# Hybrid block: mLSTM heads and gated depthwise convolution, residual output projection

A Trainium2 kernel in Tile, and a series of changes to it. Each change is traced through the code, then its result is given.

The kernel handles 2048 tokens in two halves of 1024. In each half, `unit` calls project the activations with weights split into high and low float32r parts, multiplying three pairs of high and low parts per step into the `gm` banks. Between steps, `ml_slot` issues gate stages from `gq` and mLSTM stages from `mlq`, and `pump` issues convolution and layernorm steps from `bgq` as credit allows. Both branches store to the DRAM tiles `mixs`, which the last loop multiplies by `wo`, adds to `x` and normalises. Semaphores are generated from each tile's accesses, and a tile waits for a slot of its tag until an earlier tile on it is released.

## The kernel

This version passes the check below.

~~~python
from collections import deque
from contextlib import ExitStack
import concourse.bass as bass
import concourse.tile as tile
from concourse import mybir
from concourse.bass import ds, ts
from concourse.masks import (
    make_identity,
    make_lower_triangular,
    make_upper_triangular,
)
from concourse._compat import with_exitstack
F32 = mybir.dt.float32
F32R = mybir.dt.float32r
AF = mybir.ActivationFunctionType
ALU = mybir.AluOpType
P = 128
D = 1024
SEQ = 2048
HT = 1024
NH = 4
HD = 256
L = 128
NCH = HT // L
NB = 8
CW = 31
EPS = 1e-6
BIG = 1e30
VW = HD + 2
V_NG, V_CB, V_LG, V_LB, V_MG, V_CW = 0, 8, 16, 24, 32, 40
NVEC = 40 + NB * CW
@with_exitstack
def hybrid_block_kernel(
    ctx: ExitStack,
    tc: tile.TileContext,
    x: bass.AP,
    xT: bass.AP,
    wu: bass.AP,
    wv0: bass.AP,
    wo: bass.AP,
    vecs: bass.AP,
    bg: bass.AP,
    fg: bass.AP,
    out: bass.AP,
):
    nc = tc.nc
    HP = 2000
    PUMP = 0.5
    WARM = 16
    def pool(name, bufs, **kw):
        return ctx.enter_context(tc.tile_pool(name=name, bufs=bufs, **kw))
    cp = pool("cp", 1)
    up = pool("up", 8)
    wp = pool("wp", 4)
    rp = pool("rp", 2)
    k4p = pool("k4p", 7)
    ozp = pool("ozp", 4)
    vp = pool("vp", 4)
    cvp = pool("cvp", 2)
    yp = pool("yp", 1)
    nmp = pool("nmp", 2)
    k2p = pool("k2p", 4)
    mlp = pool("mlp", 2)
    sp = pool("sp", 2)
    gp = pool("gp", 1)
    gm = pool("gm", 5, space=bass.MemoryType.PSUM)
    tp = pool("tp", 1, space=bass.MemoryType.PSUM)
    acc = pool("acc", 2, space=bass.MemoryType.PSUM)
    dr = pool("dr", 1, space=bass.MemoryType.DRAM)
    ones = cp.tile([P, P], F32, name="ones")
    nc.gpsimd.memset(ones, 1.0)
    wu_ = sp.tile([P, 1], F32, name="warm", bufs=1)
    nc.scalar.activation(wu_, ones[:, 0:1], AF.Sigmoid)
    wps = acc.tile([P, 512], F32, tag="acc", name="warm_ps")
    for i in range(WARM):
        nc.tensor.matmul(wps[:, :P], ones, ones, start=True, stop=True)
    ident = cp.tile([P, P], F32, name="ident")
    make_identity(nc, ident)
    invd = cp.tile([P, 1], F32, name="invd")
    nc.gpsimd.memset(invd, 1.0 / D)
    tri = cp.tile([P, P], F32, name="tri")
    make_upper_triangular(nc, tri, val=1.0, diag=True)
    maskb = cp.tile([P, P], F32, name="maskb")
    make_lower_triangular(nc, maskb, val=BIG, diag=False)
    nhalf = cp.tile([P, 8], F32, name="nhalf")
    nc.gpsimd.memset(nhalf, -0.5)
    epsc = cp.tile([P, 1], F32, name="epsc")
    nc.gpsimd.memset(epsc, EPS)
    econst = cp.tile([P, NCH], F32, name="econst")
    nc.gpsimd.memset(econst, 2.718281828459045)
    vec = cp.tile([P, NVEC], F32, name="vec")
    with tc.high_priority(offset=2 * HP):
        nc.sync.dma_start(vec[:, :V_CW], vecs[:, :V_CW])
    nc.sync.dma_start(vec[:, V_CW:], vecs[:, V_CW:])
    bgt = cp.tile([P, 8], F32, name="bgt")
    nc.sync.dma_start(bgt, bg[0].partition_broadcast(P))
    halo = cp.tile([P, NB, CW - 1], F32, name="halo")
    nc.gpsimd.memset(halo, 0.0)
    def col(base, i):
        return vec[:, base + i : base + i + 1]
    ysc = [dr.tile([P, NB, HT], F32, name=f"ysc{h}") for h in range(2)]
    zsc = [dr.tile([P, NB, HT], F32, name=f"zsc{h}") for h in range(2)]
    csc = [dr.tile([P, 2, VW], F32, name=f"csc{h}") for h in range(NH)]
    nsc = [dr.tile([NH, HT], F32, name=f"nsc{h}") for h in range(2)]
    mixs = [dr.tile([P, 16, 512], F32, name=f"mixs{b}") for b in range(4)]
    bgq = deque()
    credit = [0.0]
    def push(cost, fn):
        bgq.append((cost, fn))
    hold = [0]
    pin = [False]
    def in_turn(ins):
        if pin[0]:
            tc.keep_in_program_order(ins)
            pin[0] = False
    def pump(us):
        credit[0] += us
        if hold[0] > 0:
            hold[0] -= 1
            credit[0] = min(credit[0], 25.0)
            return
        while bgq and credit[0] > 0:
            cost, fn = bgq.popleft()
            fn()
            credit[0] -= cost
        if not bgq:
            credit[0] = min(credit[0], 0.0)
    def drain():
        while bgq:
            bgq.popleft()[1]()
        credit[0] = 0.0
    mlq = deque()
    gq = []
    def gate_step(everything=False):
        while gq:
            if gq[0][0] > 0 and not everything:
                gq[0][0] -= 1
                return
            try:
                gq[0][0] = next(gq[0][1]) - 1
            except StopIteration:
                gq.clear()
            if not everything:
                return
    def ml_slot():
        gate_step()
        if mlq:
            for fn in mlq.popleft():
                fn()
    def ml_drain():
        while mlq:
            ml_slot()
    def first_hand():
        return tc.high_priority(offset=HP)
    wsrc = []
    wtile = {}
    wstate = {"raw": 0, "prep": 0}
    raws = {}
    def w_load(j):
        ap, n = wsrc[j]
        r = rp.tile([P, 1056], F32, tag="raw", name=f"wr{j}")
        raws[j] = (r, n)
        if j > 0:
            with first_hand():
                nc.sync.dma_start(r[:, : 2 * n], ap)
    def w_first(half):
        r, n = raws[0]
        with first_hand():
            nc.sync.dma_start(r[:, half * n : (half + 1) * n], wsrc[0][0][:, 2 * half : 2 * half + 2, :])
    def w_prep(i):
        with first_hand():
            w_prep_(i)
    def w_prep_(i):
        r, n = raws[i // 2]
        s = r[:, (i % 2) * n : (i % 2 + 1) * n]
        hi = wp.tile([P, 528], F32R, tag="wh", name=f"wh{i}")
        lo = wp.tile([P, 528], F32R, tag="wl", name=f"wl{i}")
        nc.scalar.copy(hi[:, :n], s)
        nc.gpsimd.tensor_tensor(out=lo[:, :n], in0=s, in1=hi[:, :n].bitcast(F32), op=ALU.subtract)
        wtile[i] = (hi, lo)
    WAHEAD = 3
    def w_advance(i):
        while wstate["prep"] <= min(i + WAHEAD, 2 * len(wsrc) - 1):
            k = wstate["prep"]
            while wstate["raw"] <= min(k // 2 + 1, len(wsrc) - 1):
                w_load(wstate["raw"])
                wstate["raw"] += 1
            w_prep(k)
            wstate["prep"] += 1
    uh, ul = {}, {}
    rstd = {}
    sums = {}
    def u_rstd(hf):
        sm = sums[hf]
        rs = sp.tile([P, NCH], F32, tag="rs8", name=f"rs_{hf}")
        rb = cp.tile([P, HT], F32, tag="rb", name=f"rb_{hf}")
        for g in range(2):
            ps = acc.tile([P, 512], F32, tag="acc", name=f"us_{hf}_{g}")
            for i in range(4):
                o = g * 512 + i * P
                nc.tensor.matmul(ps[:, i : i + 1], sm[:, o : o + P], invd, start=True, stop=True)
            rg = rs[:, 4 * g : 4 * g + 4]
            nc.vector.tensor_scalar(out=rg, in0=ps[:, 0:4], scalar1=EPS, scalar2=None, op0=ALU.add)
            nc.gpsimd.tensor_tensor(out=rg, in0=rg, in1=nhalf[:, 0:4], op=ALU.pow)
            bc = bcast_cols(rg, 4, f"u{hf}_{g}")
            nc.scalar.copy(rb[:, g * 512 : (g + 1) * 512], bc[:, :512])
        rstd["c"], rstd["b"] = rs, rb
    def bcast_cols(cols, n, nm):
        ps = acc.tile([P, 512], F32, tag="acc", name=f"bc_{nm}")
        dg = k2p.tile([P, 4, P], F32, tag="k2", name=f"dg_{nm}")
        nc.vector.tensor_tensor(
            out=dg[:, :n], in0=ident.unsqueeze(1).broadcast_to([P, n, P]),
            in1=cols.unsqueeze(2).broadcast_to([P, n, P]), op=ALU.mult,
        )
        nc.tensor.matmul(ps[:, : n * P], ones, dg[:, :n].rearrange("p a b -> p (a b)"), start=True, stop=True)
        return ps
    def utiles(key):
        h_ = up.tile([P, 1024], F32R, tag="uh", name=f"uh_{key[0]}_{key[1]}")
        l_ = up.tile([P, 1024], F32R, tag="ul", name=f"ul_{key[0]}_{key[1]}")
        uh[key], ul[key] = h_, l_
        return h_, l_
    def split(key, src):
        h_, l_ = utiles(key)
        nc.scalar.copy(h_, src)
        nc.vector.tensor_tensor(out=l_, in0=src, in1=h_.bitcast(F32), op=ALU.subtract)
    def u_kc(hf, kc, parts=1):
        with first_hand():
            r = k4p.tile([P, HT], F32, tag="k4", name=f"xr_{hf}_{kc}")
            h_, l_ = utiles((f"u{hf}", kc))
            n = HT // parts
            for i in range(parts):
                nc.sync.dma_start(r[:, i * n : (i + 1) * n], xT[hf, kc][:, i * n : (i + 1) * n])
            for i in range(parts):
                sl = slice(i * n, (i + 1) * n)
                nc.scalar.activation(h_[:, sl], r[:, sl], AF.Identity, scale=col(V_NG, kc))
                nc.vector.scalar_tensor_tensor(
                    out=l_[:, sl], in0=r[:, sl], scalar=col(V_NG, kc), in1=h_[:, sl].bitcast(F32),
                    op0=ALU.mult, op1=ALU.subtract,
                )
        if kc == 0:
            sums[hf] = ozp.tile([P, HT], F32, tag="oz", name=f"sm_{hf}")
            nc.scalar.activation(sums[hf], r, AF.Square)
        else:
            nc.scalar.activation(r, r, AF.Square)
            nc.vector.tensor_tensor(out=sums[hf], in0=sums[hf], in1=r, op=ALU.add)
    mraw = {}
    def m_load(b, kp):
        r = cvp.tile([P, 1024], F32, tag="c", name=f"mr_{b}_{kp}")
        nc.sync.dma_start(r.rearrange("p (a t) -> p a t", a=2), mixs[b][:, 2 * kp : 2 * kp + 2, :])
        mraw[b, kp] = r
    def m_kc(b, kp):
        with first_hand():
            for j in range(kp, min(kp + 2, 8)):
                if (b, j) not in mraw:
                    m_load(b, j)
            split((f"m{b}", kp), mraw[b, kp])
    wpos = [0]
    def unit(kind, nk, kpt, ncol, opnd, evac, step_us=2.6, hook=None, toks=None, ntail=0):
        ps = [gm.tile([P, 512], F32, tag="gm", name=f"gm_{wpos[0]}_{i}") for i in range(4)]
        base = wpos[0]
        def products(kc, i):
            wh, wl = wtile[base + kc // kpt]
            o = (kc % kpt) * ncol
            ah, al = opnd(kc)
            first, last = kc == 0, kc == nk - 1
            for pi, (wt, at) in enumerate(((wh, ah), (wh, al), (wl, ah))):
                st, sp_ = first and pi == 0, last and pi == 2
                if kind == "fm":
                    cb, tb = i % 2, i // 2
                    nc.tensor.matmul(
                        ps[i], wt[:, o + cb * P : o + (cb + 1) * P], at[:, tb * 512 : (tb + 1) * 512],
                        start=st, stop=sp_,
                    )
                elif kind == "tm2":
                    for t2 in range(2):
                        t = 2 * i + t2
                        nc.tensor.matmul(
                            ps[i][:, t2 * 256 : (t2 + 1) * 256], at[:, t * P : (t + 1) * P],
                            wt[:, o : o + ncol],
                            start=st and t2 == 0, stop=sp_, skip_group_check=True,
                        )
                else:
                    t = toks[i]
                    nc.tensor.matmul(
                        ps[i][:, :ncol], at[:, t * P : (t + 1) * P], wt[:, o : o + ncol],
                        start=st, stop=sp_,
                    )
        tail = nk - ntail
        for kc in range(tail):
            w_advance(base + kc // kpt)
            if hook is not None:
                hook(kc)
            for i in range(4):
                products(kc, i)
            ml_slot()
            pump(step_us * PUMP)
        for kc in range(tail, nk):
            w_advance(base + kc // kpt)
        wpos[0] += nk // kpt
        for i in range(4):
            for kc in range(tail, nk):
                products(kc, i)
            if hook is not None:
                for kc in range(tail + i * ntail // 4, tail + (i + 1) * ntail // 4):
                    hook(kc)
            with first_hand():
                evac(i, ps[i])
            for _ in range(ntail // 4):
                ml_slot()
                pump(step_us * PUMP)
    q_t, k_t, v_t, oz_t = {}, {}, {}, {}
    gate = {}
    def ev_q(hf, h):
        def f(i, ps):
            cb, tb = i % 2, i // 2
            if cb == 0:
                q_t[h, tb] = k4p.tile([P, 2, 512], F32, tag="k4", name=f"q_{hf}_{h}_{tb}")
            nc.scalar.copy(q_t[h, tb][:, cb, :], ps)
        return f
    def ev_k(hf, h):
        def f(i, ps):
            cb, tb = i % 2, i // 2
            if cb == 0:
                k_t[h, tb] = k4p.tile([P, 2, 512], F32, tag="k4", name=f"k_{hf}_{h}_{tb}")
            nc.scalar.activation(k_t[h, tb][:, cb, :], ps, AF.Identity, scale=HD ** -0.5)
        return f
    def v_alloc(hf, h, i):
        v_t[h, i] = vp.tile([P, 2, 2, VW], F32R, tag="v", name=f"v_{hf}_{h}_{i}")
        vf = v_t[h, i].bitcast(F32)
        nc.gpsimd.memset(vf[:, :, :, HD:VW], 0.0)
        nc.gpsimd.memset(vf[:, 0, :, HD : HD + 1], 1.0)
    def v_split(v, j, ps, rc):
        nc.scalar.activation(v[:, 0, j, :HD], ps, AF.Identity, scale=rc)
        nc.vector.scalar_tensor_tensor(
            out=v[:, 1, j, :HD], in0=ps, scalar=rc, in1=v[:, 0, j, :HD].bitcast(F32),
            op0=ALU.mult, op1=ALU.subtract,
        )
    def ev_v(hf, h):
        def f(i, ps):
            v_alloc(hf, h, i)
            for j in range(2):
                v_split(
                    v_t[h, i], j, ps[:, j * HD : (j + 1) * HD], rstd["c"][:, 2 * i + j : 2 * i + j + 1]
                )
        return f
    def ev_v0(hf, g, gt):
        def f(i, ps):
            t = 4 * g + i
            if t % 2 == 0:
                v_alloc(hf, 0, t // 2)
            rc = rstd["c"][:, t : t + 1]
            v_split(v_t[0, t // 2], t % 2, ps[:, :HD], rc)
            nc.vector.scalar_tensor_tensor(
                out=gt[:, t, :], in0=ps[:, HD : HD + 8], scalar=rc, in1=bgt, op0=ALU.mult, op1=ALU.add
            )
        return f
    def ev_o(hf, h):
        def f(i, ps):
            oz_t[h, i] = ozp.tile([P, 2, 2, HD], F32, tag="oz", name=f"oz_{hf}_{h}_{i}")
            for j in range(2):
                nc.scalar.activation(
                    oz_t[h, i][:, 0, j], ps[:, j * HD : (j + 1) * HD], AF.Sigmoid,
                    scale=rstd["c"][:, 2 * i + j : 2 * i + j + 1],
                )
        return f
    def ev_z(hf, h):
        def f(i, ps):
            t = oz_t[h, i]
            for j in range(2):
                pv = ps[:, j * HD : (j + 1) * HD]
                rc = rstd["c"][:, 2 * i + j : 2 * i + j + 1]
                nc.scalar.activation(t[:, 1, j], pv, AF.Sigmoid, scale=rc)
                nc.vector.scalar_tensor_tensor(
                    out=t[:, 1, j], in0=pv, scalar=rc, in1=t[:, 1, j], op0=ALU.mult, op1=ALU.mult
                )
        return f
    def gates(hf, gt):
        n = NH * NCH
        def t32(nm, bufs=None):
            return gp.tile([P, NH, NCH], F32, name=f"{nm}{hf}", tag=nm, bufs=bufs)
        iv = gt[:, :, 0:4].rearrange("p c h -> p h c")
        fv = gt[:, :, 4:8].rearrange("p c h -> p h c")
        mn = t32("g_mn")
        nc.vector.tensor_scalar(out=mn, in0=fv, scalar1=0.0, scalar2=None, op0=ALU.min)
        na = t32("g_na")
        nc.vector.tensor_scalar(out=na, in0=fv, scalar1=0.0, scalar2=None, op0=ALU.max)
        nc.vector.tensor_tensor(out=na, in0=mn, in1=na, op=ALU.subtract)
        y = t32("g_y")
        for h in range(NH):
            nc.gpsimd.tensor_tensor(out=y[:, h], in0=econst, in1=na[:, h], op=ALU.pow)
        s = t32("g_s")
        nc.vector.tensor_scalar(out=s, in0=y, scalar1=2.0, scalar2=None, op0=ALU.add)
        nc.vector.reciprocal(s, s)
        nc.vector.tensor_tensor(out=s, in0=s, in1=y, op=ALU.mult)
        s2 = t32("g_s2")
        nc.vector.tensor_tensor(out=s2, in0=s, in1=s, op=ALU.mult)
        p = t32("g_p")
        nc.vector.tensor_scalar(out=p, in0=s2, scalar1=1.0 / 17, scalar2=None, op0=ALU.mult)
        for d in (15, 13, 11, 9, 7, 5, 3):
            nc.vector.scalar_tensor_tensor(out=p, in0=p, scalar=1.0 / d, in1=s2, op0=ALU.add, op1=ALU.mult)
        nc.vector.scalar_tensor_tensor(out=p, in0=p, scalar=1.0, in1=s, op0=ALU.add, op1=ALU.mult)
        lf = t32("g_lf")
        nc.vector.scalar_tensor_tensor(out=lf, in0=p, scalar=-2.0, in1=mn, op0=ALU.mult, op1=ALU.add)
        yield 5
        hold[0] = 0
        pin[0] = True
        ps = acc.tile([P, 512], F32, tag="acc", name=f"g_ps{hf}")
        nc.tensor.matmul(ps[:, :n], tri, lf.rearrange("p a b -> p (a b)"), start=True, stop=True)
        b = t32("g_b")
        nc.vector.tensor_copy(b, ps[:, :n].rearrange("p (a b) -> p a b", a=NH))
        a = t32("g_a", 2)
        nc.vector.tensor_tensor(out=a, in0=iv, in1=b, op=ALU.subtract)
        yield 2
        ps2 = acc.tile([P, 512], F32, tag="acc", name=f"g_ps2{hf}")
        nc.tensor.transpose(ps2[:n, 0:P], a.rearrange("p a b -> p (a b)"), ident)
        nc.tensor.transpose(ps2[:n, P : 2 * P], b.rearrange("p a b -> p (a b)"), ident)
        ab = gp.tile([n, 2 * P], F32, tag="g_ab", name=f"g_ab{hf}")
        nc.vector.tensor_copy(ab, ps2[:n, : 2 * P])
        cm = gp.tile([n, P], F32, tag="g_cm", name=f"g_cm{hf}")
        nc.vector.tensor_tensor_scan(
            out=cm, data0=ab[:, :P], data1=ab[:, :P], initial=-3e38, op0=ALU.max, op1=ALU.max
        )
        yield 3
        ps3 = acc.tile([P, 512], F32, tag="acc", name=f"g_ps3{hf}")
        nc.tensor.matmul(ps3[0:1, 0:n], cm[:, P - 1 : P], ident[:n, :n], start=True, stop=True)
        nc.tensor.matmul(ps3[0:1, n : 2 * n], ab[:, 2 * P - 1 : 2 * P], ident[:n, :n], start=True, stop=True)
        rw = gp.tile([1, 2, NH, NCH], F32, tag="g_rw", name=f"g_rw{hf}")
        nc.vector.tensor_copy(rw.rearrange("o a h c -> o (a h c)"), ps3[0:1, : 2 * n])
        mp = gp.tile([1, NH, NCH + 1], F32, tag="g_mp", name=f"g_mp{hf}", bufs=2)
        if hf == 0:
            nc.vector.memset(mp[:, :, 0:1], -BIG)
        else:
            nc.vector.tensor_copy(mp[:, :, 0:1], gate["mp"][:, :, NCH : NCH + 1])
        gate["mp"] = mp
        for h in range(NH):
            nc.vector.tensor_tensor_scan(
                out=mp[:, h, 1:], data0=rw[:, 0, h, :], data1=rw[:, 1, h, :],
                initial=mp[:, h, 0:1], op0=ALU.max, op1=ALU.add,
            )
        r2 = gp.tile([1, 2, NH, NCH], F32, tag="g_r2", name=f"g_r2{hf}")
        nc.vector.tensor_copy(r2[:, 0], mp[:, :, :NCH])
        nc.vector.tensor_tensor(out=r2[:, 1], in0=r2[:, 0], in1=rw[:, 0], op=ALU.max)
        r2f = r2.rearrange("o a h c -> o (a h c)")
        yield 5
        ps4 = acc.tile([P, 512], F32, tag="acc", name=f"g_ps4{hf}")
        nc.tensor.matmul(ps4[:, : 2 * n], ones[0:1, :], r2f, start=True, stop=True)
        nc.tensor.matmul(ps4[:n, P : P + 1], r2f[:, :n], ones[0:1, 0:1], start=True, stop=True)
        bc = gp.tile([P, 2, NH, NCH], F32, tag="g_bc", name=f"g_bc{hf}", bufs=2)
        nc.vector.tensor_copy(bc.rearrange("p a h c -> p (a h c)"), ps4[:, : 2 * n])
        mc = gp.tile([n, 1], F32, tag="g_mc", name=f"g_mc{hf}")
        nc.vector.tensor_copy(mc, ps4[:n, P : P + 1])
        nm = cm
        nc.vector.tensor_scalar(out=nm, in0=cm, scalar1=mc, scalar2=-1.0, op0=ALU.max, op1=ALU.mult)
        nc.sync.dma_start(nsc[hf].rearrange("h (c t) -> (h c) t", c=NCH), nm)
        yield 3
        ps5 = acc.tile([P, 512], F32, tag="acc", name=f"g_ps5{hf}")
        nc.tensor.transpose(ps5[:, :n], nm, ident[:n, :n])
        en = t32("g_en", 2)
        nc.vector.tensor_tensor(out=en, in0=ps5[:, :n].rearrange("p (a b) -> p a b", a=NH), in1=b, op=ALU.subtract)
        wa = t32("g_wa", 2)
        nc.vector.tensor_tensor(out=wa, in0=a, in1=bc[:, 1], op=ALU.subtract)
        so = t32("g_so", 2)
        nc.vector.tensor_tensor(out=so, in0=bc[:, 0], in1=bc[:, 1], op=ALU.subtract)
        for t in (en, wa, so):
            nc.scalar.activation(t, t, AF.Exp)
        rc = rstd["c"]
        ri = gp.tile([P, NCH], F32, name=f"g_ri{hf}", tag="g_ri")
        nc.vector.reciprocal(ri, rc)
        nc.vector.tensor_tensor(out=en, in0=en, in1=ri.unsqueeze(1).broadcast_to([P, NH, NCH]), op=ALU.mult)
        nc.vector.tensor_tensor(out=wa, in0=wa, in1=rc.unsqueeze(1).broadcast_to([P, NH, NCH]), op=ALU.mult)
        gate["rc"] = rc
        gate["a"], gate["en"], gate["wa"], gate["so"], gate["bc"] = a, en, wa, so, bc
    def mlstm(hf, h):
        ml_drain()
        gate_step(True)
        a, en, wa, so, bc, rc = (gate[k] for k in ("a", "en", "wa", "so", "bc", "rc"))
        cs = mlp.tile([P, 2, VW], F32, tag="cs", name=f"cs_{hf}_{h}")
        if hf == 1:
            nc.sync.dma_start(cs, csc[h])
        SP, STG = 3, (0, 2, 3, 4)
        slots = [[] for _ in range(SP * (NCH - 1) + STG[3] + 1)]
        dec = {}
        def decay(tb):
            def f():
                nm = nmp.tile([P, 4, P], F32, tag="nm", name=f"nm_{hf}_{h}_{tb}")
                nc.sync.dma_start(
                    nm.rearrange("p c t -> p (c t)"),
                    nsc[hf][h, tb * 512 : (tb + 1) * 512].partition_broadcast(P),
                )
                ee = nmp.tile([P, 4, P], F32, tag="nm", name=f"ee_{hf}_{h}_{tb}")
                nc.gpsimd.tensor_tensor(
                    out=ee, in0=nm, in1=maskb.unsqueeze(1).broadcast_to([P, 4, P]), op=ALU.subtract
                )
                dec[tb] = (nm, ee)
            return f
        chl = {}
        def halves(f, shape, tag, nm_, bufs=1):
            hi = mlp.tile([P, *shape], F32R, tag=tag + "h", name=f"{tag}h_{nm_}", bufs=bufs)
            lo = mlp.tile([P, *shape], F32R, tag=tag + "l", name=f"{tag}l_{nm_}", bufs=bufs)
            nc.scalar.copy(hi, f)
            nc.vector.tensor_tensor(out=lo, in0=f, in1=hi.bitcast(F32), op=ALU.subtract)
            return hi, lo
        def state_split(d, nm_):
            chl[d] = halves(cs[:, d], [VW], f"c{d}", nm_)
        def products3(ps, a2, b2, start, stop):
            (ah, al), (bh, bl) = a2, b2
            for i, (x_, y_) in enumerate(((ah, bh), (ah, bl), (al, bh))):
                nc.tensor.matmul(ps, x_, y_, start=start and i == 0, stop=stop and i == 2)
        if hf == 1:
            for d in range(2):
                state_split(d, f"{hf}_{h}_i")
        def chunk(c):
            tb, cc = c // 4, c % 4
            q, k = q_t[h, tb], k_t[h, tb]
            nm_ = f"{hf}_{h}_{c}"
            first = hf == 0 and c == 0
            sl = slice(cc * P, (cc + 1) * P)
            last = hf == 1 and c == NCH - 1
            v = [v_t[h, c // 2][:, i, c % 2, :] for i in range(2)]
            sg = oz_t[h, c // 2][:, 0, c % 2, :]
            sz = oz_t[h, c // 2][:, 1, c % 2, :]
            t = {}
            def s0():
                nm, ee = dec[tb]
                tc.keep_in_program_order(
                    nc.scalar.activation(ee[:, cc], ee[:, cc], AF.Exp, bias=a[:, h, c : c + 1])
                )
                sk = tp.tile([P, 512], F32, tag="tp", name=f"sk_{nm_}")
                for d in range(2):
                    nc.tensor.matmul(sk[:, :P], k[:, d, sl], q[:, d, sl], start=d == 0, stop=d == 1)
                if not last:
                    for d in range(2):
                        nc.tensor.transpose(sk[:, (d + 1) * P : (d + 2) * P], k[:, d, sl], ident)
                w = mlp.tile([P, P], F32, tag="w", name=f"w_{nm_}", bufs=1)
                nc.vector.scalar_tensor_tensor(
                    out=w, in0=sk[:, :P], scalar=rc[:, c : c + 1], in1=ee[:, cc], op0=ALU.mult, op1=ALU.mult
                )
                if not last:
                    kw = mlp.tile([P, 2, HD], F32R, tag="kw", name=f"kw_{nm_}")
                    wac = wa[:, h, c : c + 1]
                    nc.scalar.activation(kw[:, 0], sk[:, P : P + HD], AF.Identity, scale=wac)
                    nc.vector.scalar_tensor_tensor(
                        out=kw[:, 1], in0=sk[:, P : P + HD], scalar=wac, in1=kw[:, 0].bitcast(F32),
                        op0=ALU.mult, op1=ALU.subtract,
                    )
                    t["kw"] = kw
                t["w"] = halves(w, [P], "ws", nm_)
                if not first:
                    tc.keep_in_program_order(
                        nc.scalar.activation(nm[:, cc], nm[:, cc], AF.Exp, bias=bc[:, 0, h, c : c + 1])
                    )
                    qs = mlp.tile([P, 2, P], F32, tag="qs", name=f"qs_{nm_}", bufs=1)
                    nc.vector.tensor_tensor(
                        out=qs, in0=q[:, :, sl], in1=nm[:, cc : cc + 1, :].broadcast_to([P, 2, P]), op=ALU.mult
                    )
                    t["qs"] = halves(qs, [2, P], "qss", nm_)
            def state(d):
                if last:
                    return
                kv = acc.tile([P, 512], F32, tag="acc", name=f"kv_{nm_}_{d}")
                sd = slice(d * P, (d + 1) * P)
                kw = t["kw"]
                products3(kv[:, :VW], (kw[:, 0, sd], kw[:, 1, sd]), v, True, True)
                if first:
                    nc.vector.tensor_copy(cs[:, d], kv[:, :VW])
                else:
                    nc.vector.scalar_tensor_tensor(
                        out=cs[:, d], in0=cs[:, d], scalar=so[:, h, c : c + 1],
                        in1=kv[:, :VW], op0=ALU.mult, op1=ALU.add,
                    )
                if c == NCH - 1:
                    if d == 1:
                        nc.sync.dma_start(csc[h], cs)
                else:
                    state_split(d, nm_)
            def s1():
                num = acc.tile([P, 512], F32, tag="acc", name=f"num_{nm_}")
                products3(num[:, :VW], t["w"], v, True, first)
                if not first:
                    qh, ql = t["qs"]
                    for d in range(2):
                        products3(num[:, :VW], (qh[:, d], ql[:, d]), chl[d], False, d == 1)
                state(0)
                dn = sp.tile([P, 1], F32, tag="dn", name=f"dn_{nm_}")
                dc = num[:, HD : HD + 1]
                nc.vector.tensor_scalar(
                    out=dn, in0=dc, scalar1=-1.0, scalar2=en[:, h, c : c + 1], op0=ALU.mult, op1=ALU.max
                )
                nc.vector.tensor_tensor(out=dn, in0=dn, in1=dc, op=ALU.max)
                nc.vector.reciprocal(dn, dn)
                hm = mlp.tile([P, HD + 1], F32, tag="hm", name=f"hm_{nm_}")
                nc.gpsimd.memset(hm[:, HD:], EPS ** 0.5 * HD ** 0.5)
                nc.vector.scalar_tensor_tensor(
                    out=hm[:, :HD], in0=num[:, :HD], scalar=dn, in1=sg, op0=ALU.mult, op1=ALU.mult
                )
                sq = mlp.tile([P, HD + 1], mybir.dt.bfloat16, tag="sq", name=f"sq_{nm_}", bufs=1)
                ss = sp.tile([P, 1], F32, tag="ss", name=f"ss_{nm_}")
                nc.scalar.activation(sq, hm, AF.Square, scale=HD ** -0.5, accum_out=ss)
                nc.gpsimd.tensor_tensor(out=ss, in0=ss, in1=nhalf[:, 0:1], op=ALU.pow)
                t["hm"], t["ss"] = hm, ss
            def s2():
                state(1)
                hm = t["hm"][:, :HD]
                nc.vector.scalar_tensor_tensor(
                    out=hm, in0=hm, scalar=t["ss"], in1=sz, op0=ALU.mult, op1=ALU.mult
                )
            def s3():
                hm = t["hm"]
                mt = tp.tile([P, 512], F32, tag="tp", name=f"mt_{nm_}")
                for d in range(2):
                    nc.tensor.transpose(mt[:, d * P : (d + 1) * P], hm[:, d * P : (d + 1) * P], ident)
                if cc % 2 == 0:
                    dec["mo"] = k2p.tile([P, 2, 256], F32, tag="k2", name=f"mo_{nm_}")
                mo = dec["mo"]
                for d in range(2):
                    nc.scalar.activation(
                        mo[:, d, (cc % 2) * P : (cc % 2 + 1) * P], mt[:, d * P : (d + 1) * P],
                        AF.Identity, scale=col(V_MG, 2 * h + d),
                    )
                if cc % 2 == 1:
                    nc.sync.dma_start(
                        mixs[2 * hf + tb][:, 2 * h : 2 * h + 2, (cc - 1) * P : (cc + 1) * P], mo
                    )
            for i, fn in enumerate((s0, s1, s2, s3)):
                slots[SP * c + STG[i]].insert(0, fn)
        for c in range(NCH):
            chunk(c)
        decay(0)()
        slots[SP * 2 + 1].append(decay(1))
        mlq.extend(slots)
    convs = deque()
    def ev_glu(hf, b):
        st = {}
        def f(i, ps):
            cb, tb = i % 2, i // 2
            if i == 0:
                while convs and bgq and len(convs) >= 2:
                    bgq.popleft()[1]()
                convs.append(b)
                c = cvp.tile([P, CW - 1 + HT], F32, tag="c", name=f"c_{hf}_{b}")
                st["c"] = c
                nc.gpsimd.tensor_copy(c[:, : CW - 1], halo[:, b, :])
            c = st["c"]
            sl = slice(CW - 1 + tb * 512, CW - 1 + (tb + 1) * 512)
            rbt = rstd["b"][:, tb * 512 : (tb + 1) * 512]
            if cb == 0:
                nc.vector.tensor_tensor(out=c[:, sl], in0=ps, in1=rbt, op=ALU.mult)
                return
            g = k2p.tile([P, 512], F32, tag="k2", name=f"g_{hf}_{b}_{tb}")
            nc.vector.tensor_tensor(out=g, in0=ps, in1=rbt, op=ALU.mult)
            nc.scalar.activation(g, g, AF.Sigmoid)
            nc.gpsimd.tensor_tensor(out=c[:, sl], in0=c[:, sl], in1=g, op=ALU.mult)
            if tb == 1:
                if hf == 0:
                    nc.gpsimd.tensor_copy(halo[:, b, :], c[:, HT:])
                conv(hf, b, c)
        return f
    def conv(hf, b, c):
        hold_ = {}
        NP = 1
        H2 = HT // NP
        def tap0():
            hold_["y"] = yp.tile([P, HT], F32, tag="y", name=f"y_{hf}_{b}")
            for i in range(NP):
                ins = nc.vector.tensor_scalar(
                    out=hold_["y"][:, i * H2 : (i + 1) * H2], in0=c[:, i * H2 : (i + 1) * H2],
                    scalar1=col(V_CW, b * CW), scalar2=col(V_CB, b), op0=ALU.mult, op1=ALU.add,
                )
                tc.keep_in_program_order(ins)
        def tap(j):
            def f():
                for i in range(NP):
                    y = hold_["y"][:, i * H2 : (i + 1) * H2]
                    tc.keep_in_program_order(nc.vector.scalar_tensor_tensor(
                        out=y, in0=c[:, j + i * H2 : j + (i + 1) * H2], scalar=col(V_CW, b * CW + j), in1=y,
                        op0=ALU.mult, op1=ALU.add,
                    ))
            return f
        def fin():
            y = hold_["y"]
            nc.sync.dma_start(ysc[hf][:, b, :], y)
            convs.popleft()
        push(0.6, tap0)
        for j in range(1, CW):
            push(1.15, tap(j))
        push(0.1, fin)
    def ev_zc(hf, j):
        def f(i, ps):
            cb, tb = i % 2, i // 2
            t = k2p.tile([P, 512], F32, tag="k2", name=f"zc_{hf}_{j}_{i}")
            nc.vector.tensor_tensor(out=t, in0=ps, in1=rstd["b"][:, tb * 512 : (tb + 1) * 512], op=ALU.mult)
            nc.scalar.activation(t, t, AF.Silu)
            nc.sync.dma_start(zsc[hf][:, 2 * j + cb, tb * 512 : (tb + 1) * 512], t)
        return f
    def layernorm(hf, blk):
        t0 = blk * 256
        nm_ = f"{hf}_{blk}"
        st = {}
        def load():
            st["y"] = []
            for g in range(2):
                t = k4p.tile([P, 4, 256], F32, tag="k4", name=f"ly_{nm_}_{g}")
                nc.sync.dma_start(t, ysc[hf][:, 4 * g : 4 * g + 4, t0 : t0 + 256])
                st["y"].append(t)
        def block_sum(y0, y1, q):
            nc.vector.tensor_tensor(out=q, in0=y0, in1=y1, op=ALU.add)
            nc.vector.tensor_tensor(out=q[:, 0:2], in0=q[:, 0:2], in1=q[:, 2:4], op=ALU.add)
            nc.vector.tensor_tensor(out=q[:, 0], in0=q[:, 0], in1=q[:, 1], op=ALU.add)
        def add_y():
            st["s"] = k4p.tile([P, 4, 256], F32, tag="k4", name=f"ls_{nm_}")
            block_sum(st["y"][0], st["y"][1], st["s"])
        def mean():
            ps = acc.tile([P, 512], F32, tag="acc", name=f"lm_{nm_}")
            nc.tensor.matmul(ps[:, :256], ones, st["s"][:, 0], start=True, stop=True)
            m = mlp.tile([P, 256], F32, tag="lnm", name=f"lnm_{nm_}", bufs=1)
            nc.scalar.mul(m, ps[:, :256], 1.0 / D)
            st["m"] = m
        def center(g):
            def f():
                y = st["y"][g]
                in_turn(nc.vector.tensor_tensor(
                    out=y, in0=y, in1=st["m"].unsqueeze(1).broadcast_to([P, 4, 256]), op=ALU.subtract
                ))
                q = k4p.tile([P, 4, 256], F32, tag="k4", name=f"lq_{nm_}_{g}")
                nc.scalar.activation(q, y, AF.Square)
                st["q", g] = q
            return f
        def add_sq():
            block_sum(st["q", 0], st["q", 1], st["q", 0])
        def var():
            q = st["q", 0]
            ps = acc.tile([P, 512], F32, tag="acc", name=f"lv_{nm_}")
            for i in range(2):
                nc.tensor.matmul(ps[:, i : i + 1], q[:, 0, i * P : (i + 1) * P], invd, start=True, stop=True)
            rs = sp.tile([P, 2], F32, tag="lrs", name=f"lrs_{nm_}")
            nc.vector.tensor_scalar(out=rs, in0=ps[:, 0:2], scalar1=EPS, scalar2=None, op0=ALU.add)
            nc.gpsimd.tensor_tensor(out=rs, in0=rs, in1=nhalf[:, 0:2], op=ALU.pow)
            bc = bcast_cols(rs, 2, f"l{nm_}")
            m = mlp.tile([P, 256], F32, tag="lnm", name=f"lnr_{nm_}", bufs=1)
            nc.scalar.copy(m, bc[:, :256])
            st["m"] = m
            st["z"] = []
            for g in range(2):
                t = k4p.tile([P, 4, 256], F32, tag="k4", name=f"lz_{nm_}_{g}")
                nc.sync.dma_start(t, zsc[hf][:, 4 * g : 4 * g + 4, t0 : t0 + 256])
                st["z"].append(t)
        def scale(g):
            def f():
                y = st["y"][g]
                nc.vector.tensor_tensor(
                    out=y, in0=y, in1=st["m"].unsqueeze(1).broadcast_to([P, 4, 256]), op=ALU.mult
                )
                for i in range(4):
                    b = 4 * g + i
                    nc.scalar.activation(y[:, i], y[:, i], AF.Silu, scale=col(V_LG, b), bias=col(V_LB, b))
            return f
        def fin(g):
            def f():
                y = st["y"][g]
                nc.vector.tensor_tensor(out=y, in0=y, in1=st["z"][g], op=ALU.mult)
                nc.sync.dma_start(
                    mixs[2 * hf + blk // 2][:, 8 + 4 * g : 12 + 4 * g, (blk % 2) * 256 : (blk % 2 + 1) * 256], y
                )
            return f
        push(0.1, load)
        push(2.1, add_y)
        push(0.1, mean)
        push(1.1, center(0))
        push(1.1, center(1))
        push(2.1, add_sq)
        push(0.6, var)
        push(1.1, scale(0))
        push(1.1, scale(1))
        push(1.1, fin(0))
        push(1.1, fin(1))
    WID = {}
    n = 0
    for b in range(NB):
        WID["g", b] = n
        n += 1
    for h in range(NH):
        for nm in ("o", "z", "q", "k") + (("v",) if h else ()):
            WID[nm, h] = n
            n += 1
    for j in range(4):
        WID["c", j] = n
        n += 1
    seq = []
    for hf in range(2):
        s = [("g", 0)]
        for h in range(NH):
            s += [("v", h)] + ([("g", 1)] if h == 0 else []) + [("o", h), ("z", h), ("q", h), ("k", h)]
            if h < 3:
                s += [("g", 2 * h + 2), ("g", 2 * h + 3)]
        s += [("c", j) for j in range(4)]
        seq.append(s)
        for u in s:
            if u == ("v", 0):
                for _ in range(2):
                    for g in range(2):
                        wsrc.append((wv0[g], 528))
            else:
                for g in range(2):
                    wsrc.append((wu[WID[u], g], 512))
    for b in range(4):
        for nn in range(2):
            for g in range(8):
                wsrc.append((wo[nn, g], 512))
    w_load(0)
    wstate["raw"] = 1
    w_first(0)
    w_prep(0)
    u_kc(0, 0, 2)
    w_first(1)
    w_prep(1)
    wstate["prep"] = 2
    for kc in range(1, 8):
        u_kc(0, kc)
        if kc == 3:
            w_load(1)
            wstate["raw"] = 2
            w_advance(0)
    u_rstd(0)
    for hf in range(2):
        gt = gp.tile([P, NCH, 8], F32, tag="g_gt", name=f"gt{hf}", bufs=2)
        key = f"u{hf}"
        def opnd(kc, key=key):
            return uh[key, kc], ul[key, kc]
        s = seq[hf]
        hold[0] = 10**6
        for ui, (nm, i) in enumerate(s):
            hook = None
            if ui == len(s) - 1:
                if hf == 0:
                    def hook(kc):
                        if kc >= 1:
                            u_kc(1, kc - 1)
                else:
                    def hook(kc):
                        if kc >= 1:
                            m_kc(0, kc - 1)
            if nm == "g":
                unit("fm", 8, 2, 256, opnd, ev_glu(hf, i), hook=hook)
            elif nm == "c":
                unit("fm", 8, 2, 256, opnd, ev_zc(hf, i), hook=hook)
            elif nm == "q":
                unit("fm", 8, 2, 256, opnd, ev_q(hf, i), hook=hook)
            elif nm == "k":
                unit("fm", 8, 2, 256, opnd, ev_k(hf, i), hook=hook)
                mlstm(hf, i)
            elif nm == "o":
                unit("tm2", 8, 2, 256, opnd, ev_o(hf, i), hook=hook)
            elif nm == "z":
                unit("tm2", 8, 2, 256, opnd, ev_z(hf, i), hook=hook)
            elif i > 0:
                unit("tm2", 8, 2, 256, opnd, ev_v(hf, i), hook=hook)
            else:
                for g in range(2):
                    unit("tm", 8, 2, 264, opnd, ev_v0(hf, g, gt), step_us=1.35, toks=[4 * g + i for i in range(4)])
                gq.append([0, gates(hf, gt)])
                gate_step()
        if hf == 0:
            u_kc(1, 7)
            u_rstd(1)
        else:
            m_kc(0, 7)
        if hf == 1:
            ml_drain()
            drain()
        for blk in range(4):
            layernorm(hf, blk)
    fgt = yp.tile([P, D], F32, tag="y", name="fgt")
    nc.sync.dma_start(fgt, fg[0].partition_broadcast(P))
    ht, fss = {}, {}
    def ev_out(b, nn):
        def f(i, ps):
            t = ht[b, i]
            hs = slice(nn * 512, (nn + 1) * 512)
            tail = b == 3
            nc.vector.tensor_tensor(out=t[:, hs], in0=ps, in1=t[:, hs], op=ALU.add)
            sq = k2p.tile([P, 512], F32, tag="k2", name=f"fsq_{b}_{i}_{nn}")
            ss = sp.tile([P, 1], F32, tag=f"fss{nn}", name=f"fss_{b}_{i}_{nn}", bufs=4)
            nc.scalar.activation(sq, t[:, hs], AF.Square, scale=D ** -0.5, accum_out=ss)
            if nn == 0:
                nc.gpsimd.tensor_tensor(out=ss, in0=ss, in1=epsc, op=ALU.add)
                fss[b, i] = ss
                if tail:
                    nc.vector.tensor_tensor(out=t[:, hs], in0=t[:, hs], in1=fgt[:, hs], op=ALU.mult)
                return
            nc.gpsimd.tensor_tensor(out=ss, in0=ss, in1=fss[b, i], op=ALU.add)
            nc.gpsimd.tensor_tensor(out=ss, in0=ss, in1=nhalf[:, 0:1], op=ALU.pow)
            t0 = b * 512 + i * P
            if tail:
                nc.vector.scalar_tensor_tensor(
                    out=t[:, hs], in0=t[:, hs], scalar=ss, in1=fgt[:, hs], op0=ALU.mult, op1=ALU.mult
                )
                nc.scalar.activation(t[:, :512], t[:, :512], AF.Identity, scale=ss)
                nc.sync.dma_start(out[0, t0 : t0 + P, hs], t[:, hs])
                nc.sync.dma_start(out[0, t0 : t0 + P, :512], t[:, :512])
                return
            nc.vector.scalar_tensor_tensor(out=t, in0=t, scalar=ss, in1=fgt, op0=ALU.mult, op1=ALU.mult)
            nc.sync.dma_start(out[0, t0 : t0 + P, :], t)
        return f
    for b in range(4):
        if b == 2:
            drain()
        for nn in range(2):
            hook = None
            if nn == 0:
                def hook(kc, b=b):
                    if kc >= 8 and kc % 2 == 0:
                        i = kc // 2 - 4
                        ht[b, i] = ozp.tile([P, D], F32, tag="oz", name=f"ht_{b}_{i}")
                        t0 = b * 512 + i * P
                        nc.sync.dma_start(ht[b, i], x[t0 : t0 + P, :])
            elif b < 3:
                def hook(kc, b=b):
                    if kc >= 2 and kc % 2 == 0:
                        m_kc(b + 1, kc // 2 - 1)
            def opnd(kc, b=b):
                h_, l_ = uh[f"m{b}", kc // 2], ul[f"m{b}", kc // 2]
                o = (kc % 2) * 512
                return h_[:, o : o + 512], l_[:, o : o + 512]
            unit("tm", 16, 1, 512, opnd, ev_out(b, nn), hook=hook, toks=[0, 1, 2, 3],
                 ntail=4 if (b, nn) == (3, 1) else 0)
        if b < 3:
            m_kc(b + 1, 7)
def kernel(x, norm_g, w_in, b_gates, mh_norm_g, conv_w, conv_b, conv_ln_g, conv_ln_b, w_out, final_norm_g):
    import numpy as np
    import concourse.bacc as _bacc
    import concourse.tile as _tile
    from concourse.bass_utils import run_bass_kernel_spmd as _run
    x = np.asarray(x)[0]
    w = np.asarray(w_in)[0]
    q0, k0, v0, o0, z0 = (i * 1024 for i in range(5))
    g0 = 5 * 1024
    a0 = g0 + 8
    s0, c0 = a0 + 1024, a0 + 2048
    def cols(idx):
        return w[:, idx].reshape(2, 4, P, len(idx)).transpose(0, 2, 1, 3)
    r = np.arange
    us = []
    for b in range(NB):
        us.append(cols(np.concatenate([a0 + b * 128 + r(128), s0 + b * 128 + r(128)])))
    for h in range(NH):
        for base in (o0, z0, q0, k0) + ((v0,) if h else ()):
            us.append(cols(base + h * 256 + r(256)))
    for j in range(4):
        us.append(cols(c0 + j * 256 + r(256)))
    wo = np.asarray(w_out)[0].reshape(8, 2, P, 2, 512).transpose(3, 0, 2, 1, 4)
    def fm(a):
        return np.asarray(a).reshape(8, P).T
    cw = np.asarray(conv_w)[0].reshape(CW, 8, P).transpose(2, 1, 0).reshape(P, NB * CW)
    arrays = {
        "x": x,
        "xT": x.T.reshape(8, P, 2, HT).transpose(2, 0, 1, 3),
        "wu": np.stack(us),
        "wv0": cols(np.concatenate([v0 + r(256), g0 + r(8)])),
        "wo": wo,
        "vecs": np.concatenate(
            [fm(norm_g[0]), fm(conv_b[0]), fm(conv_ln_g[0]), fm(conv_ln_b[0]), fm(mh_norm_g[0]), cw], axis=1
        ),
        "bg": np.asarray(b_gates).reshape(1, 8),
        "fg": np.asarray(final_norm_g).reshape(1, D),
    }
    arrays = {f"in_{k}": np.ascontiguousarray(v) for k, v in arrays.items()}
    nc = _bacc.Bacc("TRN2", target_bir_lowering=False, num_devices=1)
    args = [
        nc.dram_tensor(k, v.shape, mybir.dt.from_np(v.dtype), kind="ExternalInput").ap() for k, v in arrays.items()
    ]
    o = nc.dram_tensor("out_0", (1, SEQ, D), F32, kind="ExternalOutput").ap()
    with _tile.TileContext(nc, schedule_with_timeline_sim=True) as tc:
        hybrid_block_kernel(tc, *args, o)
    res = _run(nc, [arrays], core_ids=[0])
    return res.results[0]["out_0"]
~~~

## The check

Each version is built for the chip and then run in the instruction-level simulator with its race detector on. The run must end, and the outputs must be finite and agree with the reference within bounds. A version can fail by a data race (a PSUM bank conflict among them), a semaphore race, a deadlock, NaN or inf, wrong values, a read of memory that it has not written, or a refusal by the build. The simulator fills memory that was never written with NaN and refuses most reads of bytes that still belong to an earlier tile. Tile gives a tile its slot at its first write; tiles of one tag take their slots in the order in which the code first writes them, while other ready work may be reordered; a deadlock over slots is found when the kernel is built.

## Change 1, to the kernel above

~~~diff
--- before.py
+++ after.py
@@ -47,6 +47,7 @@
     HP = 2000
     PUMP = 0.5
     WARM = 16
+    PAD, ODD = 8, 48
     def pool(name, bufs, **kw):
         return ctx.enter_context(tc.tile_pool(name=name, bufs=bufs, **kw))
     cp = pool("cp", 1)
@@ -157,7 +158,7 @@
     wstate = {"raw": 0, "prep": 0}
     raws = {}
     def w_load(j):
-        ap, n = wsrc[j]
+        ap, n, _ = wsrc[j]
         r = rp.tile([P, 1056], F32, tag="raw", name=f"wr{j}")
         raws[j] = (r, n)
         if j > 0:
@@ -172,11 +173,13 @@
             w_prep_(i)
     def w_prep_(i):
         r, n = raws[i // 2]
+        odd = wsrc[i // 2][2]
         s = r[:, (i % 2) * n : (i % 2 + 1) * n]
-        hi = wp.tile([P, 528], F32R, tag="wh", name=f"wh{i}")
-        lo = wp.tile([P, 528], F32R, tag="wl", name=f"wl{i}")
-        nc.scalar.copy(hi[:, :n], s)
-        nc.gpsimd.tensor_tensor(out=lo[:, :n], in0=s, in1=hi[:, :n].bitcast(F32), op=ALU.subtract)
+        both = wp.tile([P, 1152], F32R, tag="w", name=f"w{i}")
+        o2 = 576 if n == 528 else odd + 512
+        hi, lo = both[:, odd : odd + n], both[:, o2 : o2 + n]
+        nc.scalar.copy(hi, s)
+        nc.gpsimd.tensor_tensor(out=lo, in0=s, in1=hi.bitcast(F32), op=ALU.subtract)
         wtile[i] = (hi, lo)
     WAHEAD = 3
     def w_advance(i):
@@ -392,21 +395,21 @@
         nc.vector.tensor_scalar(out=s, in0=y, scalar1=2.0, scalar2=None, op0=ALU.add)
         nc.vector.reciprocal(s, s)
         nc.vector.tensor_tensor(out=s, in0=s, in1=y, op=ALU.mult)
-        s2 = t32("g_s2")
+        s2 = t32("g_na")
         nc.vector.tensor_tensor(out=s2, in0=s, in1=s, op=ALU.mult)
-        p = t32("g_p")
+        p = t32("g_y")
         nc.vector.tensor_scalar(out=p, in0=s2, scalar1=1.0 / 17, scalar2=None, op0=ALU.mult)
         for d in (15, 13, 11, 9, 7, 5, 3):
             nc.vector.scalar_tensor_tensor(out=p, in0=p, scalar=1.0 / d, in1=s2, op0=ALU.add, op1=ALU.mult)
         nc.vector.scalar_tensor_tensor(out=p, in0=p, scalar=1.0, in1=s, op0=ALU.add, op1=ALU.mult)
-        lf = t32("g_lf")
+        lf = t32("g_na")
         nc.vector.scalar_tensor_tensor(out=lf, in0=p, scalar=-2.0, in1=mn, op0=ALU.mult, op1=ALU.add)
         yield 5
         hold[0] = 0
         pin[0] = True
         ps = acc.tile([P, 512], F32, tag="acc", name=f"g_ps{hf}")
         nc.tensor.matmul(ps[:, :n], tri, lf.rearrange("p a b -> p (a b)"), start=True, stop=True)
-        b = t32("g_b")
+        b = t32("g_s")
         nc.vector.tensor_copy(b, ps[:, :n].rearrange("p (a b) -> p a b", a=NH))
         a = t32("g_a", 2)
         nc.vector.tensor_tensor(out=a, in0=iv, in1=b, op=ALU.subtract)
@@ -531,7 +534,7 @@
                 if not last:
                     for d in range(2):
                         nc.tensor.transpose(sk[:, (d + 1) * P : (d + 2) * P], k[:, d, sl], ident)
-                w = mlp.tile([P, P], F32, tag="w", name=f"w_{nm_}", bufs=1)
+                w = mlp.tile([P, P + 1], F32, tag="w", name=f"w_{nm_}", bufs=1)[:, :P]
                 nc.vector.scalar_tensor_tensor(
                     out=w, in0=sk[:, :P], scalar=rc[:, c : c + 1], in1=ee[:, cc], op0=ALU.mult, op1=ALU.mult
                 )
@@ -593,7 +596,7 @@
                 nc.vector.scalar_tensor_tensor(
                     out=hm[:, :HD], in0=num[:, :HD], scalar=dn, in1=sg, op0=ALU.mult, op1=ALU.mult
                 )
-                sq = mlp.tile([P, HD + 1], mybir.dt.bfloat16, tag="sq", name=f"sq_{nm_}", bufs=1)
+                sq = mlp.tile([P, HD + 2], mybir.dt.bfloat16, tag="w", name=f"sq_{nm_}", bufs=1)[:, : HD + 1]
                 ss = sp.tile([P, 1], F32, tag="ss", name=f"ss_{nm_}")
                 nc.scalar.activation(sq, hm, AF.Square, scale=HD ** -0.5, accum_out=ss)
                 nc.gpsimd.tensor_tensor(out=ss, in0=ss, in1=nhalf[:, 0:1], op=ALU.pow)
@@ -798,14 +801,14 @@
             if u == ("v", 0):
                 for _ in range(2):
                     for g in range(2):
-                        wsrc.append((wv0[g], 528))
+                        wsrc.append((wv0[g], 528, 0))
             else:
                 for g in range(2):
-                    wsrc.append((wu[WID[u], g], 512))
+                    wsrc.append((wu[WID[u], g], 512, ODD if u[0] in "ozv" else 0))
     for b in range(4):
         for nn in range(2):
             for g in range(8):
-                wsrc.append((wo[nn, g], 512))
+                wsrc.append((wo[nn, g], 512, 0))
     w_load(0)
     wstate["raw"] = 1
     w_first(0)
@@ -822,7 +825,7 @@
             w_advance(0)
     u_rstd(0)
     for hf in range(2):
-        gt = gp.tile([P, NCH, 8], F32, tag="g_gt", name=f"gt{hf}", bufs=2)
+        gt = gp.tile([P, NCH, 8], F32, tag="g_gt", name=f"gt{hf}")
         key = f"u{hf}"
         def opnd(kc, key=key):
             return uh[key, kc], ul[key, kc]
~~~

The change packs each weight's high and low parts into one `wp` tile at chosen offsets, lets gate scratch tiles share tags, puts `sq` on `w`'s tag, and single-buffers `gt`. Two things are to be checked: whether every tile on `g_na`, `g_y` and `g_s` is last read before its successor's first write, and whether `w` and `sq` alternate in their one slot without a circular wait.

`t32` gives each of these tags one slot of 128 bytes. On `g_na`, `na` is last read by the four `ALU.pow` calls that write `y`; `s2` is written from `s`, which needs all of `y`. `s2` is last read in the `d` = 3 pass, and `lf` is written two instructions later. On `g_y`, `y` is last read in the multiply into `s`, before `p`. On `g_s`, `s` is last read in the closing multiply of `p`, and `b` follows the matmul on `lf`. The first half's `b` and `gt` are last read inside `gates`, which `gate_step` finishes before the second half writes either tag. Each predecessor is done first.

Stage `s0` of chunk c runs in slot 3c and `s1` in slot 3c + 2, so `w` and `sq` alternate, each 516 bytes. `w` is read only by the two instructions of `halves`, inside `s0`. `sq` has no reader, and its writer needs `hm` and `num` of the same chunk, nothing of the next `s0`. Every wait on the slot points backwards, so no circle exists. The packed weight halves do not overlap: they take columns 0 to 527 and 576 to 1103 when n is 528, and end at column 1071 of 1152 at most when n is 512.

Verdict: it passes the check.

Result: the version passed the check.

## Change 2, on top of change 1

~~~diff
--- before.py
+++ after.py
@@ -46,7 +46,7 @@
     nc = tc.nc
     HP = 2000
     PUMP = 0.5
-    WARM = 16
+    WARM = 14
     PAD, ODD = 8, 48
     def pool(name, bufs, **kw):
         return ctx.enter_context(tc.tile_pool(name=name, bufs=bufs, **kw))
@@ -70,6 +70,9 @@
     dr = pool("dr", 1, space=bass.MemoryType.DRAM)
     ones = cp.tile([P, P], F32, name="ones")
     nc.gpsimd.memset(ones, 1.0)
+    vec = cp.tile([P, NVEC], F32, name="vec")
+    with tc.high_priority(offset=2 * HP):
+        nc.scalar.dma_start(vec[:, :V_CW], vecs[:, :V_CW])
     wu_ = sp.tile([P, 1], F32, name="warm", bufs=1)
     nc.scalar.activation(wu_, ones[:, 0:1], AF.Sigmoid)
     wps = acc.tile([P, 512], F32, tag="acc", name="warm_ps")
@@ -167,7 +170,9 @@
     def w_first(half):
         r, n = raws[0]
         with first_hand():
-            nc.sync.dma_start(r[:, half * n : (half + 1) * n], wsrc[0][0][:, 2 * half : 2 * half + 2, :])
+            (nc.sync if half else nc.scalar).dma_start(
+                r[:, half * n : (half + 1) * n], wsrc[0][0][:, 2 * half : 2 * half + 2, :]
+            )
     def w_prep(i):
         with first_hand():
             w_prep_(i)
@@ -218,8 +223,8 @@
         nc.tensor.matmul(ps[:, : n * P], ones, dg[:, :n].rearrange("p a b -> p (a b)"), start=True, stop=True)
         return ps
     def utiles(key):
-        h_ = up.tile([P, 1024], F32R, tag="uh", name=f"uh_{key[0]}_{key[1]}")
-        l_ = up.tile([P, 1024], F32R, tag="ul", name=f"ul_{key[0]}_{key[1]}")
+        both = up.tile([P, 2048], F32R, tag="u", name=f"u_{key[0]}_{key[1]}")
+        h_, l_ = both[:, :1024], both[:, 1024:]
         uh[key], ul[key] = h_, l_
         return h_, l_
     def split(key, src):
@@ -790,9 +795,10 @@
         n += 1
     seq = []
     for hf in range(2):
-        s = [("g", 0)]
+        s = [("g", 0)] if hf else [("q", 0), ("g", 0)]
         for h in range(NH):
-            s += [("v", h)] + ([("g", 1)] if h == 0 else []) + [("o", h), ("z", h), ("q", h), ("k", h)]
+            s += [("v", h)] + ([("g", 1)] if h == 0 else []) + [("o", h), ("z", h)]
+            s += [("q", h), ("k", h)] if hf or h else [("k", h)]
             if h < 3:
                 s += [("g", 2 * h + 2), ("g", 2 * h + 3)]
         s += [("c", j) for j in range(4)]
@@ -823,7 +829,6 @@
             w_load(1)
             wstate["raw"] = 2
             w_advance(0)
-    u_rstd(0)
     for hf in range(2):
         gt = gp.tile([P, NCH, 8], F32, tag="g_gt", name=f"gt{hf}")
         key = f"u{hf}"
@@ -833,6 +838,10 @@
         hold[0] = 10**6
         for ui, (nm, i) in enumerate(s):
             hook = None
+            if (hf, ui) == (0, 1):
+                def hook(kc):
+                    if kc == 3:
+                        u_rstd(0)
             if ui == len(s) - 1:
                 if hf == 0:
                     def hook(kc):
@@ -897,9 +906,12 @@
                 nc.vector.scalar_tensor_tensor(
                     out=t[:, hs], in0=t[:, hs], scalar=ss, in1=fgt[:, hs], op0=ALU.mult, op1=ALU.mult
                 )
-                nc.scalar.activation(t[:, :512], t[:, :512], AF.Identity, scale=ss)
+                if i < 3:
+                    nc.vector.tensor_scalar(out=t[:, :512], in0=t[:, :512], scalar1=ss, scalar2=None, op0=ALU.mult)
+                else:
+                    nc.scalar.activation(t[:, :512], t[:, :512], AF.Identity, scale=ss)
                 nc.sync.dma_start(out[0, t0 : t0 + P, hs], t[:, hs])
-                nc.sync.dma_start(out[0, t0 : t0 + P, :512], t[:, :512])
+                (nc.sync if i < 3 else nc.scalar).dma_start(out[0, t0 : t0 + P, :512], t[:, :512])
                 return
             nc.vector.scalar_tensor_tensor(out=t, in0=t, scalar=ss, in1=fgt, op0=ALU.mult, op1=ALU.mult)
             nc.sync.dma_start(out[0, t0 : t0 + P, :], t)
~~~

The change loads `vec` early on the scalar queue while keeping its later allocation, merges each `uh`/`ul` pair, runs `("q", 0)` first, and defers `u_rstd(0)` into a hook. Two things are to be checked: whether the second `vec` can take its slot in `cp` and be the one all readers use, and whether `rstd` is set before any evacuation reads it.

Both allocations read `cp.tile([P, NVEC], F32, name="vec")`, so they share one tag and its single slot of 1152 bytes. The first tile has one access, the write by `nc.scalar.dma_start`, and no reader. Its release depends on that DMA alone, and the second tile's first write waits for the release, so the two queues never write the slot together. The name `vec` is rebound before `col` is defined, and columns 0 to 39 and 40 to 287 are both loaded after the rebinding. Every reader gets the second, full tile.

The first half's list now starts with `("q", 0)`, whose `ev_q` copies `ps` and reads no `rstd`. `("g", 0)` is unit 1; its `hook` calls `u_rstd(0)` at `kc == 3`, while `evac` follows all eight steps. `sums[0]` is complete in the code by then, since the eight `u_kc` calls precede the units. `ev_glu` therefore finds `rstd["b"]`, and the later `ev_v0` finds `rstd["c"]`.

Verdict: it passes the check.

Result: the version passed the check.

## Change 3, on top of change 2

~~~diff
--- before.py
+++ after.py
@@ -45,7 +45,6 @@
 ):
     nc = tc.nc
     HP = 2000
-    PUMP = 0.5
     WARM = 14
     PAD, ODD = 8, 48
     def pool(name, bufs, **kw):
@@ -92,13 +91,11 @@
     nc.gpsimd.memset(epsc, EPS)
     econst = cp.tile([P, NCH], F32, name="econst")
     nc.gpsimd.memset(econst, 2.718281828459045)
-    vec = cp.tile([P, NVEC], F32, name="vec")
-    with tc.high_priority(offset=2 * HP):
-        nc.sync.dma_start(vec[:, :V_CW], vecs[:, :V_CW])
     nc.sync.dma_start(vec[:, V_CW:], vecs[:, V_CW:])
     bgt = cp.tile([P, 8], F32, name="bgt")
     nc.sync.dma_start(bgt, bg[0].partition_broadcast(P))
     halo = cp.tile([P, NB, CW - 1], F32, name="halo")
+    cp.tile([P, PAD], F32, name="pad")
     nc.gpsimd.memset(halo, 0.0)
     def col(base, i):
         return vec[:, base + i : base + i + 1]
@@ -109,6 +106,7 @@
     mixs = [dr.tile([P, 16, 512], F32, name=f"mixs{b}") for b in range(4)]
     bgq = deque()
     credit = [0.0]
+    rate = [0.5]
     def push(cost, fn):
         bgq.append((cost, fn))
     hold = [0]
@@ -121,7 +119,7 @@
         credit[0] += us
         if hold[0] > 0:
             hold[0] -= 1
-            credit[0] = min(credit[0], 25.0)
+            credit[0] = min(credit[0], 25.0 if rate[0] == 0.5 else 6.0)
             return
         while bgq and credit[0] > 0:
             cost, fn = bgq.popleft()
@@ -301,7 +299,7 @@
             for i in range(4):
                 products(kc, i)
             ml_slot()
-            pump(step_us * PUMP)
+            pump(step_us * rate[0])
         for kc in range(tail, nk):
             w_advance(base + kc // kpt)
         wpos[0] += nk // kpt
@@ -315,7 +313,7 @@
                 evac(i, ps[i])
             for _ in range(ntail // 4):
                 ml_slot()
-                pump(step_us * PUMP)
+                pump(step_us * rate[0])
     q_t, k_t, v_t, oz_t = {}, {}, {}, {}
     gate = {}
     def ev_q(hf, h):
@@ -637,6 +635,7 @@
         slots[SP * 2 + 1].append(decay(1))
         mlq.extend(slots)
     convs = deque()
+    later = deque()
     def ev_glu(hf, b):
         st = {}
         def f(i, ps):
@@ -692,6 +691,9 @@
         for j in range(1, CW):
             push(1.15, tap(j))
         push(0.1, fin)
+        if hf == 1 and 3 <= b <= 6:
+            for _ in range(len(later) // (7 - b)):
+                bgq.append(later.popleft())
     def ev_zc(hf, j):
         def f(i, ps):
             cb, tb = i % 2, i // 2
@@ -770,17 +772,10 @@
                     mixs[2 * hf + blk // 2][:, 8 + 4 * g : 12 + 4 * g, (blk % 2) * 256 : (blk % 2 + 1) * 256], y
                 )
             return f
-        push(0.1, load)
-        push(2.1, add_y)
-        push(0.1, mean)
-        push(1.1, center(0))
-        push(1.1, center(1))
-        push(2.1, add_sq)
-        push(0.6, var)
-        push(1.1, scale(0))
-        push(1.1, scale(1))
-        push(1.1, fin(0))
-        push(1.1, fin(1))
+        return [
+            (0.1, load), (2.1, add_y), (0.1, mean), (1.1, center(0)), (1.1, center(1)), (2.1, add_sq),
+            (0.6, var), (1.1, scale(0)), (1.1, scale(1)), (1.1, fin(0)), (1.1, fin(1)),
+        ]
     WID = {}
     n = 0
     for b in range(NB):
@@ -836,6 +831,8 @@
             return uh[key, kc], ul[key, kc]
         s = seq[hf]
         hold[0] = 10**6
+        if hf == 1:
+            rate[0] = 0.58
         for ui, (nm, i) in enumerate(s):
             hook = None
             if (hf, ui) == (0, 1):
@@ -880,7 +877,7 @@
             ml_drain()
             drain()
         for blk in range(4):
-            layernorm(hf, blk)
+            (bgq if hf else later).extend(layernorm(hf, blk))
     fgt = yp.tile([P, D], F32, tag="y", name="fgt")
     nc.sync.dma_start(fgt, fg[0].partition_broadcast(P))
     ht, fss = {}, {}
~~~

The change drops the second `vec`, adds `pad`, raises the second half's pump rate, and spreads the first half's `layernorm` steps from `later` behind convolutions 3 to 6. Two things are to be checked: whether `layernorm` tiles in `k4p` can always obtain slots while `q_t` and `k_t` hold theirs, and whether the steps that write `mixs[0]` are issued before `m_load` reads it.

In the second half a step outside `("v", 0)` adds 2.6 × 0.58 = 1.508 credit. The held credit of 6.0 and the 44 steps from the fifth step of `("g", 1)`, where `gates` clears `hold`, cover convolutions 0 and 1. `bgq` is therefore empty when `("g", 2)` evacuates, so convolutions 2 and 3 put 70.4 of cost before the first block, and step 47 from there passes it. `load` and `add_y` come at `kc` 6 of `("k", 1)`, `mean` and both `center` steps after the first step of `("g", 4)`, `var` after its fourth. By `center(1)` the seven `k4` slots hold two `q_t`, two `k_t`, two `ly` and the first `lq`. The second `lq` needs another.

The first `lq` waits for `add_sq`, which reads the second; the `ly` tiles wait for steps behind `var`. In the fifth step `s3` of chunk 0 writes `mt`, then `mo` on tag `k2`. `dg` of `var` precedes `mo` on that tag and needs `add_sq`, so `mo` waits. `mt` keeps the one `tp` slot, `sk` of chunk 2 gets none, and `q_t` and `k_t` are never released. The circle is closed.

`later` yields eleven steps four times, and both blocks for `mixs[0]` precede `m_load` in the code; the deadlock comes first.

Verdict: it deadlocks.

Result: the version deadlocked.

~~~text
DeadlockException: Deadlock detected!
Tile nm_1_1_1_11663 (needed by I-11664, InstDMACopy from kernel.py::492) is waiting for a slot of tag 'nm' of pool 'nmp' (bufs=2); all of that tag's slots are held by ee_1_1_0_11344, nm_1_1_0_11342.
Tile cs_1_3_15105 (needed by I-15106, InstDMACopy from kernel.py::485) is waiting for a slot of tag 'cs' of pool 'mlp' (bufs=2); all of that tag's slots are held by cs_1_1_11332, cs_1_2_13214.
Tile v_1_2_0_12398 (needed by I-12399, InstMemset from kernel.py::336) is waiting for a slot of tag 'v' of pool 'vp' (bufs=4); all of that tag's slots are held by v_1_1_0_10550, v_1_1_1_10557, v_1_1_2_10564, v_1_1_3_10571.
Tile c_1_6_13530 (needed by I-13531, InstTensorCopy from kernel.py::649) is waiting for a slot of tag 'c' of pool 'cvp' (bufs=2); all of that tag's slots are held by c_1_4_11667, c_1_5_12005.
[cut]
~~~

## Change 4, on top of change 2

~~~diff
--- before.py
+++ after.py
@@ -45,7 +45,6 @@
 ):
     nc = tc.nc
     HP = 2000
-    PUMP = 0.5
     WARM = 14
     PAD, ODD = 8, 48
     def pool(name, bufs, **kw):
@@ -92,13 +91,11 @@
     nc.gpsimd.memset(epsc, EPS)
     econst = cp.tile([P, NCH], F32, name="econst")
     nc.gpsimd.memset(econst, 2.718281828459045)
-    vec = cp.tile([P, NVEC], F32, name="vec")
-    with tc.high_priority(offset=2 * HP):
-        nc.sync.dma_start(vec[:, :V_CW], vecs[:, :V_CW])
     nc.sync.dma_start(vec[:, V_CW:], vecs[:, V_CW:])
     bgt = cp.tile([P, 8], F32, name="bgt")
     nc.sync.dma_start(bgt, bg[0].partition_broadcast(P))
     halo = cp.tile([P, NB, CW - 1], F32, name="halo")
+    cp.tile([P, PAD], F32, name="pad")
     nc.gpsimd.memset(halo, 0.0)
     def col(base, i):
         return vec[:, base + i : base + i + 1]
@@ -109,6 +106,7 @@
     mixs = [dr.tile([P, 16, 512], F32, name=f"mixs{b}") for b in range(4)]
     bgq = deque()
     credit = [0.0]
+    rate = [0.5]
     def push(cost, fn):
         bgq.append((cost, fn))
     hold = [0]
@@ -121,7 +119,7 @@
         credit[0] += us
         if hold[0] > 0:
             hold[0] -= 1
-            credit[0] = min(credit[0], 25.0)
+            credit[0] = min(credit[0], 25.0 if rate[0] == 0.5 else 6.0)
             return
         while bgq and credit[0] > 0:
             cost, fn = bgq.popleft()
@@ -301,7 +299,7 @@
             for i in range(4):
                 products(kc, i)
             ml_slot()
-            pump(step_us * PUMP)
+            pump(step_us * rate[0])
         for kc in range(tail, nk):
             w_advance(base + kc // kpt)
         wpos[0] += nk // kpt
@@ -315,7 +313,7 @@
                 evac(i, ps[i])
             for _ in range(ntail // 4):
                 ml_slot()
-                pump(step_us * PUMP)
+                pump(step_us * rate[0])
     q_t, k_t, v_t, oz_t = {}, {}, {}, {}
     gate = {}
     def ev_q(hf, h):
@@ -637,6 +635,7 @@
         slots[SP * 2 + 1].append(decay(1))
         mlq.extend(slots)
     convs = deque()
+    later = deque()
     def ev_glu(hf, b):
         st = {}
         def f(i, ps):
@@ -770,17 +769,10 @@
                     mixs[2 * hf + blk // 2][:, 8 + 4 * g : 12 + 4 * g, (blk % 2) * 256 : (blk % 2 + 1) * 256], y
                 )
             return f
-        push(0.1, load)
-        push(2.1, add_y)
-        push(0.1, mean)
-        push(1.1, center(0))
-        push(1.1, center(1))
-        push(2.1, add_sq)
-        push(0.6, var)
-        push(1.1, scale(0))
-        push(1.1, scale(1))
-        push(1.1, fin(0))
-        push(1.1, fin(1))
+        return [
+            (0.1, load), (2.1, add_y), (0.1, mean), (1.1, center(0)), (1.1, center(1)), (2.1, add_sq),
+            (0.6, var), (1.1, scale(0)), (1.1, scale(1)), (1.1, fin(0)), (1.1, fin(1)),
+        ]
     WID = {}
     n = 0
     for b in range(NB):
@@ -836,7 +828,15 @@
             return uh[key, kc], ul[key, kc]
         s = seq[hf]
         hold[0] = 10**6
+        if hf == 1:
+            rate[0] = 0.56
         for ui, (nm, i) in enumerate(s):
+            if hf == 1 and nm == "z":
+                block = later.popleft()
+                bgq.extendleft(reversed(block))
+            elif hf == 1 and nm == "q":
+                while bgq and any(bgq[0] is w for w in block):
+                    bgq.popleft()[1]()
             hook = None
             if (hf, ui) == (0, 1):
                 def hook(kc):
@@ -880,7 +880,7 @@
             ml_drain()
             drain()
         for blk in range(4):
-            layernorm(hf, blk)
+            (bgq.extend if hf else later.append)(layernorm(hf, blk))
     fgt = yp.tile([P, D], F32, tag="y", name="fgt")
     nc.sync.dma_start(fgt, fg[0].partition_broadcast(P))
     ht, fss = {}, {}
~~~

The change drops the second `vec`, adds `pad`, raises the second half's pump rate, and puts one first-half `layernorm` block at the front of `bgq` per `z` unit, finishing it before `q`. Two things are to be checked: whether every `ysc[0]` store is issued before a block loads it, and whether the block's `k4p` tiles can obtain slots beside `q_t` and `k_t`.

One convolution costs 0.6 + 30 × 1.15 + 0.1 = 35.2, and the loop on `len(convs) >= 2` in `ev_glu` keeps at most two open, 70.4 together. After `("g", 7)` of the first half come nine units of eight steps at 2.6 × 0.5 = 1.3, which is 93.6 of credit against a debt of at most 1.15. All of `bgq` is issued, the last `fin` included. Blocks leave `later` only in the second half, so every store to `ysc[0]` precedes each `load`, and the read is tracked behind the write.

A block writes seven `k4` tiles: two `ly`, one `ls`, two `lq`, two `lz`. `k4p` has seven slots. The preceding head's 26 entries of `mlq` are used up over sixteen `g` steps, eight `v` steps and two `o` steps, or within the 32 `c` steps before head 0, so its reads of `q_t` and `k_t` stand before `z`. The `while` at `q` issues what is left of the block before the new `q_t` and `k_t`. Each tile waits only on earlier code, and no circle forms.

Verdict: it passes the check.

Result: the version passed the check.
